# A change to a kernel

A Trainium2 kernel in Tile. Each change is traced through the code before it is run; then its result is given, and at the end why.

## The inputs

From the reference program:

~~~python
D_MODEL = 1024
BATCH = 1
SEQ = 1024
DEPTH = 2
DEC_BATCH = 1
DEC_SEQ = 64
PAST_LEN = 256
CHUNK = 64
N_MIXERS = 2
N_ATTN = (DEPTH + 1) // 2
N_HGRN = DEPTH // 2
N_HEADS = 16
N_KV = 4
HEAD_DIM = 64
GROUP = N_HEADS // N_KV
ROT_DIM = HEAD_DIM // 4
ROPE_THETA = 500000.0
WINDOW = 128
WIN_CHUNKS = WINDOW // CHUNK
Q_DIM = N_HEADS * HEAD_DIM
KV_DIM = N_KV * HEAD_DIM
HG_EXPAND = 128
HG_HEADS = D_MODEL // HG_EXPAND
HG_DK = HG_EXPAND
HG_DV = D_MODEL // HG_HEADS
HG_F = HG_HEADS * HG_DK
D_FF = 4 * D_MODEL
EPS = 1e-5
kernel_name = "hybrid_swa_sink_hgrn2_stream_step"
_drawn_inputs = setup_inputs
def setup_inputs(seed: int = 0) -> dict:
    key = jax.random.key(seed)
    ks = jax.random.split(key, 20)
    f32 = jnp.float32
    def nrm(k, shape, scale):
        return jax.random.normal(k, shape, f32) * scale
    cache_rows = min(WINDOW, PAST_LEN)
    return {
        "x_prompt": nrm(ks[0], (BATCH, SEQ, D_MODEL), 1.0),
        "x_sample": nrm(ks[1], (DEC_BATCH, DEC_SEQ, D_MODEL), 1.0),
        "cache_k": nrm(ks[2], (N_ATTN, DEC_BATCH, cache_rows, N_KV, HEAD_DIM), 1.0),
        "cache_v": nrm(ks[3], (N_ATTN, DEC_BATCH, cache_rows, N_KV, HEAD_DIM), 1.0),
        "state_s": nrm(ks[4], (N_HGRN, DEC_BATCH, HG_HEADS, HG_DK, HG_DV), 0.5),
        "mixer_norm": 1.0 + nrm(ks[5], (DEPTH, D_MODEL), 0.01),
        "mlp_norm": 1.0 + nrm(ks[6], (DEPTH, D_MODEL), 0.01),
        "attn_w_qkv": nrm(ks[7], (N_ATTN, D_MODEL, Q_DIM + 2 * KV_DIM), D_MODEL ** -0.5),
        "attn_w_o": nrm(ks[8], (N_ATTN, Q_DIM, D_MODEL), Q_DIM ** -0.5),
        "attn_sinks": nrm(ks[9], (N_ATTN, N_HEADS), 0.5),
        "hgrn_w_in": nrm(ks[10], (N_HGRN, D_MODEL, 2 * HG_F + 2 * D_MODEL), D_MODEL ** -0.5),
        "hgrn_lb": nrm(ks[11], (N_HGRN, HG_F), 1.0),
        "hgrn_out_norm": 1.0 + nrm(ks[12], (N_HGRN, HG_DV), 0.01),
        "hgrn_w_o": nrm(ks[13], (N_HGRN, D_MODEL, D_MODEL), D_MODEL ** -0.5),
        "mlp_w_up": nrm(ks[14], (DEPTH, D_MODEL, D_FF), D_MODEL ** -0.5),
        "mlp_w_down": nrm(ks[15], (DEPTH, D_FF, D_MODEL), D_FF ** -0.5),
        "final_norm": 1.0 + nrm(ks[16], (D_MODEL,), 0.01),
    }
def setup_inputs(seed=0):
    import zlib
    import numpy as np
    out = dict(_drawn_inputs(seed))
    spreads = {}
    factors = {'state_s': 7.595,
     'mixer_norm': 5.296,
     'mlp_norm': 4.599,
     'attn_sinks': 8.0,
     'hgrn_out_norm': 8.0,
     'final_norm': 5.687}
    for name, (base, spread) in spreads.items():
        noise = np.random.default_rng([zlib.crc32(name.encode()), seed]).standard_normal(out[name].shape)
        drawn = base * np.exp(spread * noise) if base else spread * noise
        out[name] = __import__('jax').numpy.asarray(drawn.astype(out[name].dtype))
    for name, factor in factors.items():
        out[name] = (out[name] * factor).astype(out[name].dtype)
    return out
~~~

## The kernel

This version passes the check below. Parts that the changes do not touch are left out, as marked.

~~~python
import math
from contextlib import ExitStack
import concourse.bass as bass
import concourse.tile as tile
from concourse import mybir
from concourse.masks import make_identity
F32 = mybir.dt.float32
F32R = mybir.dt.float32r
U8 = mybir.dt.uint8
BF16 = mybir.dt.bfloat16
AF = mybir.ActivationFunctionType
ALU = mybir.AluOpType
AX = mybir.AxisListType
PSUM = bass.MemoryType.PSUM
P = 128
D = 1024
KT = D // P
TP = 1024
TS = 64
T = TP + TS
CH64 = ((0, 384), (384, 384), (768, 320))
CH3 = ((0, 364), (364, 362), (726, 362))
CHF = ((0, 416), (416, 416), (832, 256))
CH4 = ((0, 272), (272, 272), (544, 272), (816, 272))
TH = T // 2
GROUPS = (4, 8, 6, 8, 6)
NH = 16
NKV = 4
HD = 64
NF = 32
EPS = 1e-5
NLEV = 5
NA = 6
class Trunk:
    def __init__(self, ctx, tc, A, O):
        self.ctx, self.tc, self.nc, self.A, self.O = ctx, tc, tc.nc, A, O
        nc = self.nc
        self.cp = ctx.enter_context(tc.tile_pool(name="const", bufs=1))
        self.wp = ctx.enter_context(tc.tile_pool(name="weights", bufs=2))
        cp = self.cp
        nc.scalar.preload_act_table_set("natural_log_exp_and_others")
        self.queue = nc.sync
        self.xp = [None] * 4
        self.xh = [cp.tile([P, T], F32R, name=f"xh{k}") for k in range(KT)]
        self.xl = [cp.tile([P, T], F32R, name=f"xl{k}") for k in range(KT)]
        self.ident = cp.tile([P, P], F32, name="ident")
        self.ones = cp.tile([P, P], F32, name="ones")
        self.eps = cp.tile([P, 1], F32, name="eps")
        self.gains = cp.tile([P, 5, KT], F32, name="gains")
        nc.sync.dma_start(self.gains[:], A["gains"])
    def new_norm(self):
        self.due = {0, 1, 2}
        self.ss = self.rstd = self.cp.tile([P, T], F32, name="ss", tag="ss")
    def pair(self, p, dt=F32):
        return self.cp.tile([P, 2, T], dt, name=f"pair{p}", tag=f"pair{p}")
    def x(self, k):
        return self.xp[k // 2][:, k % 2, :]
    def consts(self):
        nc = self.nc
        make_identity(nc, self.ident[:])
        nc.vector.memset(self.ones[:], 1.0)
        nc.vector.memset(self.eps[:], EPS)
    def weight(self, src, n=8, into=None):
        w = []
        for a in range(0, n, 4):
            b = min(4, n - a)
            raw = self.wp.tile([P, 4, P], F32, name="raw", tag="raw", bufs=3)
            self.queue.dma_start(raw[:, :b, :], src[:, a:a + b, :])
            w += self.parts(raw[:, :b, :], into and [t[:, a:a + b, :] for t in into])
        return w
    def parts(self, raw, into=None):
        nc = self.nc
        n = raw.shape[1]
        hi, lo = into or (self.wp.tile([P, 4, P], F32R, name=f"w{t}", tag=f"w{t}", bufs=4)[:, :n, :]
                          for t in ("hi", "lo"))
        nc.scalar.copy(hi, raw)
        nc.vector.tensor_sub(lo, raw, hi.bitcast(F32))
        return [(hi[:, k, :], lo[:, k, :]) for k in range(n)]
    def product(self, w, ins, c, ps=None):
        nc = self.nc
        s, n = self.CH[c]
        ps = ps or self.bank()
        last = len(ins) - 1
        for i, ((wh, wl), (ih, il)) in enumerate(zip(w, ins)):
            nc.tensor.matmul(ps[:, :n], wh, ih[:, s:s + n], start=i == 0, stop=False)
            nc.tensor.matmul(ps[:, :n], wh, il[:, s:s + n], start=False, stop=False)
            nc.tensor.matmul(ps[:, :n], wl, ih[:, s:s + n], start=False, stop=i == last)
        return ps[:, :n], s, n
    def scaled(self, c):
        if c in self.due:
            self.due.remove(c)
            self.norm_scale(c)
    def banks(self, ctx, name, n):
        self.mm = ctx.enter_context(self.tc.tile_pool(name=name, bufs=n, space=PSUM))
    def bank(self):
        return self.mm.tile([P, 512], F32, name="mm", tag="mm")
    def xin(self):
        return [(self.xh[k], self.xl[k]) for k in range(KT)]
    def scale_part(self, gi, k, c):
        nc = self.nc
        s, n = self.CH[c]
        x = self.x(k)[:, s:s + n]
        g = self.gains[:, gi, k:k + 1]
        nc.scalar.activation(self.xh[k][:, s:s + n], x, AF.Copy, scale=g)
        nc.vector.scalar_tensor_tensor(self.xl[k][:, s:s + n], x, g, self.xh[k][:, s:s + n].bitcast(F32),
                                       ALU.mult, ALU.subtract)
    def square_part(self, k, c, sq=None, engine=None):
        nc = self.nc
        s, n = self.CH[c]
        x = self.x(k)[:, s:s + n]
        if k == 0:
            nc.scalar.activation(self.ss[:, s:s + n], x, AF.Square)
        else:
            sq = sq or self.small(n, k % 2)
            nc.scalar.activation(sq[:, :n], x, AF.Square)
            return (engine or nc.vector).tensor_add(self.ss[:, s:s + n], self.ss[:, s:s + n], sq[:, :n])
    def small(self, n, i):
        if n <= 8:
            return self.wp.tile([P, 8], F32, name="s", tag=f"s{i}", bufs=1)
        if n <= 384:
            return self.wp.tile([P, 384], F32, name="n", tag=f"n{i}", bufs=1)
        return self.big.tile([P, 512], F32, name="m", tag=f"m{i}", bufs=1)
    def inv_root(self, out, ps, n, dim):
        nc = self.nc
        v, y = self.small(n, 0), self.small(n, 1)
        nc.scalar.activation(out, ps, AF.Ln, bias=self.eps[:, 0:1], scale=1.0 / dim)
        nc.vector.tensor_scalar(v[:, :n], ps, 1.0 / dim, EPS, ALU.mult, ALU.add)
        nc.scalar.activation(out, out, AF.Exp, scale=-0.5)
        nc.scalar.activation(y[:, :n], out, AF.Square)
        nc.vector.tensor_mul(y[:, :n], y[:, :n], v[:, :n])
        nc.vector.tensor_scalar(y[:, :n], y[:, :n], -0.5, 1.5, ALU.mult, ALU.add)
        nc.vector.tensor_mul(out, out, y[:, :n])
    def norm_scale(self, c):
        nc = self.nc
        s, n = self.CH[c]
        ps = self.bank()
        nc.tensor.matmul(ps[:, :n], self.ones[:], self.ss[:, s:s + n], start=True, stop=True)
        self.inv_root(self.rstd[:, s:s + n], ps[:, :n], n, D)
    def split(self, k, c):
        nc = self.nc
        s, n = self.CH[c]
        nc.scalar.copy(self.xh[k][:, s:s + n], self.x(k)[:, s:s + n])
        nc.vector.tensor_sub(self.xl[k][:, s:s + n], self.x(k)[:, s:s + n], self.xh[k][:, s:s + n].bitcast(F32))
    def attention(self):
        nc, tc, A, O = self.nc, self.tc, self.A, self.O
        with ExitStack() as ctx:
            ap = ctx.enter_context(tc.tile_pool(name="attn", bufs=1))
            self.CH = CH64
            self.banks(ctx, "mmA", 3)
            psA = ctx.enter_context(tc.tile_pool(name="psA", bufs=1, space=PSUM))
            self.xp = [self.pair(p) for p in range(4)]
            self.queue = nc.gpsimd
            wv = [self.weight(A["w_qkv"][0])]
            for c, (s, n) in enumerate(self.CH):
                for h in range(4):
                    nc.sync.dma_start(self.xp[h][:, :, s:s + n], A["x"][:, 2 * h:2 * h + 2, s:s + n])
                if c == 0:
                    wv.append(self.weight(A["w_qkv"][1]))
            self.consts()
            self.new_norm()
            vt = ap.tile([P, 2, T], F32, name="vt", tag="qs", bufs=2)
            ps = []
            for c in range(3):
                for k in range(KT):
                    self.scale_part(0, k, c)
                for t in range(2):
                    b = psA.tile([P, 512], F32, name="v", tag=("sc", "pt")[c - 1], bufs=2) if c else None
                    ps.append(self.product(wv[t], self.xin(), c, b)[0])
            for c in range(3):
                for k in range(KT):
                    self.square_part(k, c, k and ap.tile([P, 384], F32, name="sq", tag=f"t{k % 2}", bufs=3))
# ... lines 172 to 175 left out
            sink = ap.tile([P, 8], F32, name="sink")
            nsink = ap.tile([P, 8], F32, name="nsink")
# ... lines 178 to 185 left out
            vtok = ap.tile([P, 10, 256], F32, name="vtok")
            nc.vector.memset(vtok[0:64, 9, :], 0.0)
            nc.sync.dma_start(vtok[:, 8, :], A["cache_v"])
            ptts = self.cp.tile([P, T], F32, name="ptts", tag="ss")
            ptts = [ptts[:, 384 * u:384 * u + 384].rearrange("p (n t) -> p n t", t=P) for u in range(2)]
            pbuf = [ap.tile([P, 2, 384], F32, name=f"p{i}") for i in range(2)]
            vone = [ap.tile([P, 2, 64], F32, name=f"vone{i}") for i in range(3)]
            for t in pbuf + vone:
                nc.gpsimd.memset(t[:], 0.0)
            def values(t):
                nc.sync.dma_start(O["v"][t], vt[:, t, TP - 128:T])
                for b in range(0, 9, 4):
                    pt = psA.tile([P, 4, P], F32, name="pt", tag="pt", bufs=2)
                    if b < 8:
                        for i in range(4):
                            nc.tensor.transpose(pt[:, i, :], vt[:, t, (b + i) * P:(b + i + 1) * P], self.ident[:])
                        nc.scalar.copy(vtok[:, b:b + 4, t * P:(t + 1) * P], pt[:])
                    else:
                        nc.tensor.transpose(pt[:, 0, :], vt[:, t, T - P:T], self.ident[:])
                        nc.scalar.copy(vtok[64:, 9, t * P:(t + 1) * P], pt[64:, 0, :])
            kd = [ap.tile([P, 1216], F32, name=f"kd{g}") for g in range(NKV)]
            for g in range(NKV):
                nc.sync.dma_start(kd[g][:, T:], A["cache_k"][g])
            def rope(pa, pb, place):
                wa, wb = self.weight(A["w_qkv"][pa]), self.weight(A["w_qkv"][pb])
                for c in range(3):
                    ps, s, n = self.product(wa, self.xin(), c)
                    t0 = ap.tile([P, 384], F32, name="t0", tag="t0", bufs=3)[:, :n]
                    t1 = ap.tile([P, 384], F32, name="t1", tag="t1", bufs=3)[:, :n]
# ... lines 215 to 218 left out
                    for half, (u, tab_, op) in enumerate(((t0, sr, ALU.subtract), (t1, cr, ALU.add))):
                        t2 = ap.tile([P, 384], F32, name="t2", tag="t2", bufs=2)[:, :n]
# ... lines 221 to 224 left out
            def place_k(half, u, s, n):
                for j in range(NKV):
                    src = u[32 * j:32 * j + 32, :]
                    for r in (32 * half, 64 + 32 * half):
                        (nc.gpsimd if r < 64 else nc.sync).dma_start(kd[j][r:r + 32, s:s + n], src)
                if s + n == T:
                    nc.sync.dma_start(O["k"][half], u[:, TP - 128 - s:n])
# ... lines 232 to 234 left out
            def q_group(g, qs):
                qs.append(ap.tile([P, 17, 2, 64], F32, name="qs", tag="qs", bufs=2))
                def place_q(half, u, s, n):
                    for j in range(4):
                        src = u[32 * j:32 * j + 32, :].rearrange("p (c t) -> p c t", t=64)
                        r = 64 * (j // 2) + 32 * half
                        dst = qs[0][r:r + 32, s // 64:(s + n) // 64, j % 2, :]
                        (nc.gpsimd if g == 0 and r >= 64 else nc.sync).dma_start(dst, src)
                yield from rope(4 + 2 * g, 5 + 2 * g, place_q)
            def heads(g, qs):
                o = self.xp[g] = self.pair(g)
                def scores(m):
# ... lines 247 to 253 left out
                    nmax = ap.tile([P, 2, 2], F32, name="nmax", tag="nmax", bufs=3)
                    den = ap.tile([P, 2, 2], F32, name="den", tag="den", bufs=3)
                    es = ap.tile([P, 2, 2], F32, name="es", tag="es", bufs=3)
                    ps = [psA.tile([P, 2, 256], F32, name="sc", tag="sc", bufs=2) for u in range(2)]
# ... lines 258 to 287 left out
                def values_(m, cs, ni, nu, den, pb):
                    kts = range(0 if 0 < m < 8 else 1, 3)
                    for u in range(2):
                        pt = psA.tile([P, 4, P], F32, name="pt", tag="pt", bufs=2)
# ... lines 292 to 294 left out
                    po = psA.tile([P, 2, 2, 128], F32, name="po", tag="po")
                    dv = slice(g * 64, g * 64 + 64)
                    for u in range(2):
                        def term(kt, out, v, start, stop):
                            nc.tensor.matmul(out, ptts[u][:, kt, :], v, start=start, stop=stop)
# ... lines 300 to 309 left out
                    ob = ap.tile([P, 4, 64], F32, name="ob", tag="ob")
# ... lines 311 to 313 left out
                    pq = psA.tile([P, 4, 128], F32, name="pq", tag="po")
# ... lines 315 to 327 left out
            def drain(g):
                for _ in g:
                    pass
            def mixed(main, fill, num):
                acc = 0.0
                for _ in main:
                    acc += num
                    while acc >= 1.0:
                        acc -= 1.0
                        next(fill, None)
                drain(fill)
            qs = [[] for _ in range(NKV)]
            drain(q_group(0, qs[0]))
            for g in range(3):
                mixed(heads(g, qs[g]), q_group(g + 1, qs[g + 1]), 6 / 18)
            out = self.mix_out(A["w_oa"], A["x"])
            next(out)
            mixed(heads(3, qs[3]), out, 12 / 18)
            self.queue = nc.sync
    def mix_out(self, wa, res):
        nc = self.nc
        def take(p):
            for k in (2 * p, 2 * p + 1):
                for c in range(3):
                    self.split(k, c)
            self.xp[p] = self.pair(p)
            nc.sync.dma_start(self.xp[p][:], res[:, 2 * p:2 * p + 2, :])
        for p in range(3):
            take(p)
        yield
        for d in range(NA):
            w = self.weight(wa[d], 6)
            for c in range(3):
                self.mix_acc(w, self.xin()[:6], d, c)
                yield
        take(3)
    def mix_acc(self, w, ins, d, c):
        ps, s, n = self.product(w, ins, c)
        self.nc.vector.tensor_add(self.x(d)[:, s:s + n], self.x(d)[:, s:s + n], ps)
    def mix_rest(self, wa, wb, op):
        self.new_norm()
        ins = self.xin()
        def squares(k):
            for c in range(4):
                self.square_part(k, c, engine=self.nc.gpsimd if k < NA else None)
        for d in range(NA):
            if d % 4 == 0:
                w = self.weight(wb[:, 2 * d:min(2 * NA, 2 * d + 8), :], min(8, 2 * (NA - d)))
            self.CH = CH64
            for c in range(3):
                self.mix_acc(w[2 * (d % 4):2 * (d % 4) + 2], ins[6:], d, c)
            self.CH = CH4
            squares(d)
            if d % 2:
                op.first(d // 2)
        ws = [self.weight(wa[d]) for d in range(NA, KT)]
        for c in range(4):
            for d in range(NA, KT):
                self.mix_acc(ws[d - NA], ins, d, c)
        op.first(3)
        for d in range(NA, KT):
            squares(d)
        op.rest()
    def recurrence(self):
        nc, tc, A, O = self.nc, self.tc, self.A, self.O
        with ExitStack() as ctx:
            hp = ctx.enter_context(tc.tile_pool(name="hgrn", bufs=1))
            self.CH = CH64
            self.banks(ctx, "mmB", 3)
            pb = ctx.enter_context(tc.tile_pool(name="psB", bufs=4, space=PSUM))
            def bank(shape):
                return pb.tile(shape, F32, name="pb", tag="pb")
            lb = hp.tile([P, 8], F32, name="lb")
            om = hp.tile([P, 8], F32, name="om")
            on = hp.tile([P, 1], F32, name="on")
            masks = hp.tile([P, 512], U8, name="masks")
            reset = hp.tile([P, T], BF16, name="reset")
            mf = hp.tile([P, 512], F32, name="mf", tag="tmp", bufs=2)
            nc.sync.dma_start(mf[:], A["masks"])
            nc.vector.tensor_copy(masks[:], mf[:])
            mlev = [masks[:, 64 * i:64 * i + 64] for i in range(NLEV + 1)]
# ... lines 409 to 419 left out
            sct = [hp.tile([P, 9, P], F32, name=f"sct{i}") for i in range(1)]
            for t in sct:
                nc.gpsimd.memset(t[:], 0.0)
            for p in range(4):
                nc.sync.dma_start(self.xd[:, 2 * p:2 * p + 2, :], self.xp[p][:])
                self.xp[p] = None
            def sig(out, z, sign):
                nc.scalar.activation(out, z, AF.Exp, scale=-sign)
                nc.scalar.activation(out, out, AF.Ln, bias=1.0)
                nc.scalar.activation(out, out, AF.Exp, scale=-1.0)
            def proj(piece):
                w = self.weight(A["w_in"][piece])
                z = hp.tile([P, T], F32, name="z", tag="z", bufs=3)
                for c in range(3):
                    ps, s, n = self.product(w, self.xin(), c)
                    self.scaled(c)
                    nc.vector.tensor_mul(z[:, s:s + n], ps, self.rstd[:, s:s + n])
                return z
            def tmp():
                return hp.tile([P, T], F32, name="tmp", tag="tmp", bufs=2)
            def gates(h):
                r = {}
                z = proj(8 + h)
                r["f"] = f = hp.tile([P, T], F32, name="f", tag="f")
                bk = self.pair(3) if h % 2 else hp.tile([P, 2, T], F32, name="bk", tag="bk")
                r["b"], r["kk"] = b, kk = bk[:, 0, :], bk[:, 1, :]
                o_, l_ = om[:, h:h + 1], lb[:, h:h + 1]
                sig(f[:], z[:], 1.0)
                nc.vector.tensor_scalar(f[:], f[:], o_, l_, ALU.mult, ALU.add)
                t = tmp()
                nc.scalar.activation(t[:], f[:], AF.Ln)
                nc.vector.tensor_tensor_scan(b, reset[:], t[:], 0.0, ALU.mult, ALU.add)
                sig(kk, z[:], -1.0)
                nc.vector.tensor_scalar(kk, kk, o_, None, ALU.mult)
                z = proj(h)
                r["q"] = q = hp.tile([P, 9, 192], F32, name="q", tag="q", bufs=2)
                t = tmp()
                sig(t[:], z[:], 1.0)
                nc.vector.tensor_mul(q[:, :8, :P], z[:, :TP].rearrange("p (n t) -> p n t", t=P),
                                     t[:, :TP].rearrange("p (n t) -> p n t", t=P))
                nc.vector.tensor_mul(q[:, 8, :64], z[:, TP:], t[:, TP:])
                nc.vector.tensor_mul(q[:, :8, P:], q[:, :8, 1:P:2],
                                     f[:, :TP].rearrange("p (n t) -> p n t", t=P)[:, :, 1::2])
                nc.vector.tensor_mul(q[:, 8, 64:96], q[:, 8, 1:64:2], f[:, TP + 1::2])
                z = proj(16 + h)
                r["v"] = v = hp.tile([P, 9, P], F32, name="v", tag="v", bufs=2)
                for b0 in range(0, 9, 4):
                    pt = pb.tile([P, 4, P], F32, name="pv", tag="pv", bufs=1)
                    if b0 < 8:
                        for i in range(4):
                            nc.tensor.transpose(pt[:, i, :], z[:, (b0 + i) * P:(b0 + i + 1) * P], self.ident[:])
                        nc.scalar.copy(v[:, b0:b0 + 4, :], pt[:])
                    else:
                        nc.tensor.transpose(pt[:64, 0, :], z[:, TP:], self.ident[:])
                        nc.scalar.copy(v[:64, 8, :], pt[:64, 0, :])
                z = proj(24 + h)
                r["g"] = z
                t = tmp()
                sig(t[:], z[:], 1.0)
                nc.vector.scalar_tensor_tensor(z[:], z[:], on[:, 0:1], t[:], ALU.mult, ALU.mult)
                return r
            def mix(h, r):
# ... lines 482 to 536 left out
                eb = hp.tile([P, 17], F32, name="eb", tag="eb", bufs=2)
# ... lines 538 to 559 left out
                kt = hp.tile([P, 9, P], F32, name="kt", tag="kt", bufs=1)
# ... lines 561 to 569 left out
                st = hp.tile([P, 11, P], F32, name="st", tag="st", bufs=1)
# ... lines 571 to 587 left out
            def tail(h, sc, v, q, st, g):
                p = h // 2
                if h % 2 == 0:
                    self.xp[p] = self.pair(p) if h < 6 else hp.tile([P, 2, T], F32, name="o", tag="bk")
                ov = self.x(h)
                for b0 in range(0, 9, 3):
                    po = bank([P, 3, P])
                    q2 = hp.tile([P, 3], F32, name="hss", tag="hss", bufs=2)
                    rows = P if b0 < 6 else 64
                    if b0 == 6:
                        nc.vector.memset(q2[64:, 2:3], 1.0)
                    for i in range(3):
                        n = b0 + i
                        cn = P if n < 8 else 64
                        r_ = slice(0, cn)
                        nc.tensor.matmul(po[r_, i, :], sc[r_, n, :cn], v[r_, n, :], start=True, stop=n == 0)
                        if n:
                            nc.tensor.matmul(po[r_, i, :], q[:, n, :cn], st[:, n, :],
                                             start=False, stop=True)
                        sq = self.wp.tile([P, 384], F32, name="hsq", tag="n1", bufs=1)[:, :P]
                        nc.scalar.activation(sq[r_, :], po[r_, i, :], AF.Square, accum_out=q2[r_, i:i + 1])
                    rs = hp.tile([P, 3], F32, name="hrs", tag="hrs", bufs=2)
                    self.inv_root(rs[:], q2[:], 3, P)
                    on_ = self.wp.tile([P, 384], F32, name="hon", tag="n0", bufs=1).rearrange("p (n t) -> p n t", t=P)
                    pt = po
                    for i in range(3):
                        n = b0 + i
                        cn = P if n < 8 else 64
                        r_ = slice(0, cn)
                        nc.scalar.activation(on_[r_, i, :], po[r_, i, :], AF.Copy, scale=rs[r_, i:i + 1])
                        nc.tensor.transpose(pt[:, i, :cn], on_[r_, i, :], self.ident[r_, :cn])
                    w = min(384, T - b0 * P)
                    c = slice(b0 * P, b0 * P + w)
                    nc.vector.tensor_mul(ov[:, c], pt[:].rearrange("p n t -> p (n t)")[:, :w], g[:, c])
            for h in range(8):
                r = gates(h)
                tail(h, *mix(h, r))
            for _ in self.mix_out(A["hw_oa"], self.xd):
                pass
    def operands(self, gi, ep, up):
        nc = self.nc
        eh, el = ([ep.tile([P, T], F32R, name=f"e{t}{i}", tag=f"e{t}{i}") for i in range(6)] for t in "hl")
        B = {}
        for p in range(4):
            B["b11", p] = eh[p], el[p], 0
            B["t2", p] = eh[p], el[p], 1
            B["t4", p] = eh[4 + p // 2], el[4 + p // 2], p % 2
            B["t3", p] = self.xh[p], self.xl[p], 0
            B["b21", p] = self.xh[p], self.xl[p], 1
            B["t1", p] = self.xh[4 + p], self.xl[4 + p], 0
            B["b22", p] = self.xh[4 + p], self.xl[4 + p], 1
        B = {k: (h[:, TH * i:TH * i + TH], l[:, TH * i:TH * i + TH]) for k, (h, l, i) in B.items()}
        d1 = [None] * 4
        def tt():
            return up.tile([P, TH], F32, name="tt", tag="tt", bufs=3)[:]
        def quarter(p, i, j):
            return self.xp[p][:, i, TH * j:TH * j + TH], self.gains[:, gi, 2 * p + i:2 * p + i + 1]
        def scaled(dst, x, g):
            hi, lo = dst
            nc.scalar.activation(hi, x, AF.Copy, scale=g)
            nc.vector.scalar_tensor_tensor(lo, x, g, hi.bitcast(F32), ALU.mult, ALU.subtract)
        def plain(dst, x):
            hi, lo = dst
            nc.scalar.copy(hi, x)
            nc.vector.tensor_sub(lo, x, hi.bitcast(F32))
        class Ops:
            def __getitem__(_, k):
                return B[k]
            def first(_, p):
                (x11, ga), (x12, _a), (x21, gb), (x22, _b) = (quarter(p, i, j) for i in range(2) for j in range(2))
                scaled(B["b11", p], x11, ga)
                d1[p] = up.tile([P, TH], F32, name="d1", tag="d1", bufs=4)[:]
                nc.vector.tensor_sub(d1[p], x12, x11)
                g22, t2, t4 = tt(), tt(), tt()
                nc.scalar.activation(g22, x22, AF.Copy, scale=gb)
                nc.vector.scalar_tensor_tensor(t2, d1[p], ga, g22, ALU.mult, ALU.subtract)
                plain(B["t2", p], t2)
                nc.vector.scalar_tensor_tensor(t4, x21, gb, t2, ALU.mult, ALU.add)
                plain(B["t4", p], t4)
            def rest(_):
                for p in range(4):
                    (x12, ga), (x22, gb) = quarter(p, 0, 1), quarter(p, 1, 1)
                    g22, t3 = tt(), tt()
                    nc.scalar.activation(g22, x22, AF.Copy, scale=gb)
                    nc.vector.scalar_tensor_tensor(t3, x12, ga, g22, ALU.mult, ALU.subtract)
                    plain(B["t3", p], t3)
                for p in range(4):
                    scaled(B["t1", p], d1[p], quarter(p, 0, 0)[1])
                for p in range(4):
                    scaled(B["b21", p], *quarter(p, 1, 0))
                for p in range(4):
                    scaled(B["b22", p], *quarter(p, 1, 1))
        return Ops()
    def up(self, ctx, layer, op, up):
        nc = self.nc
        pu = ctx.enter_context(self.tc.tile_pool(name=f"pu{layer}", bufs=4, space=PSUM))
        def acc():
            return pu.tile([P, 2, 512], F32, name="pu", tag="pu")[:, :, :TH // 2]
        def cols(t):
            return t.rearrange("p (c n) -> p c n", c=2)
        for j in range(2):
            out, ps = self.rstd[:, TH * j:TH * j + TH], acc()
            for c in range(2):
                nc.tensor.matmul(ps[:, c, :], self.ones[:], cols(out)[:, c, :], start=True, stop=True)
            v, y = (up.tile([P, TH], F32, name="tt", tag="tt", bufs=3)[:] for i in range(2))
            nc.vector.tensor_scalar(cols(v), ps, 1.0 / D, EPS, ALU.mult, ALU.add)
            nc.scalar.activation(cols(out), ps, AF.Ln, bias=self.eps[:, 0:1], scale=1.0 / D)
            nc.scalar.activation(out, out, AF.Exp, scale=-0.5)
            nc.scalar.activation(y, out, AF.Square)
            nc.vector.tensor_mul(y, y, v)
            nc.vector.tensor_scalar(y, y, -0.5, 1.5, ALU.mult, ALU.add)
            nc.vector.tensor_mul(out, out, y)
        for p in range(4):
            nc.sync.dma_start(self.xk[layer][:, 2 * p:2 * p + 2, :], self.xp[p][:])
        work = [self.pair(p).rearrange("p a (b n) -> p (a b) n", b=2) for p in range(4)]
        self.xp = [None] * 4
        turn = {}
        def room(name):
            i = turn[name] = turn.get(name, -1) + 1
            if name == "y":
                return work[2 + i // 4 % 2][:, i % 4, :]
            j = 2 * ("s1", "s2", "s3", "c").index(name) + i % 2
            return work[j // 4][:, j % 4, :]
        def mul(ps, w, name, more=False):
            for p in range(4):
                (wh, wl), (ih, il) = w[p], op[name, p]
                for c in range(2):
                    for i, (a, b) in enumerate(((wh, ih), (wh, il), (wl, ih))):
                        nc.tensor.matmul(ps[:, c, :], a, cols(b)[:, c, :], start=not more and p == i == 0,
                                         stop=p == 3 and i == 2, skip_group_check=True)
        def finish(t, j, a):
            y = room("y")
            r = self.rstd[:, TH * j:TH * j + TH]
            nc.vector.scalar_tensor_tensor(cols(y), a, 0.0, cols(r), ALU.max, ALU.mult)
            nc.scalar.activation(y, y, AF.Square)
            nc.sync.dma_start(self.yk[layer][t, :, TH * j:TH * j + TH], y)
        def plus(name, ps, b):
            t = cols(room(name))
            nc.vector.tensor_tensor(t, ps, b, ALU.add)
            return t
        for m in range(NF // 2):
            ta, tb = 2 * m, 2 * m + 1
            def raw(t, i, pool):
                r = pool.tile([P, 4, P], F32, name="raw", tag="raw", bufs=3)
                nc.sync.dma_start(r[:], self.A["w_up"][layer, t, i])
                return r[:]
            def diff(tag, n, f, a, b):
                t = up.tile([P, TH], F32, name=tag, tag=tag, bufs=n)[:, :4 * P].rearrange("p (k n) -> p k n", k=4)
                f(t, a, b)
                return t
            add, sub = nc.vector.tensor_add, nc.vector.tensor_sub
            a11 = raw(ta, 0, self.wp)
            b1, b2, b3, b4 = (acc() for i in range(4))
            mul(b1, self.parts(a11), "b11")
            s1 = cols(room("s1"))
            nc.scalar.copy(s1, b1)
            a21, a22 = raw(tb, 0, self.wp), raw(tb, 1, up)
            q1 = diff("d1", 4, add, a21, a22)
            q2 = diff("d1", 4, sub, a11, q1)
            mul(b2, self.parts(q2), "t2")
            s2 = plus("s2", b2, s1)
            q3 = diff("tt", 3, sub, a21, a11)
            mul(b3, self.parts(q3), "t3")
            s3 = plus("s3", b3, s2)
# ... lines 752 to 755 left out
            finish(ta, 0, b1)
            mul(b3, self.parts(a22), "t4", True)
            finish(tb, 0, plus("c", b3, s2))
            q4 = diff("tt", 3, add, a12, q2)
            mul(b4, self.parts(q4), "b22", True)
            finish(ta, 1, plus("c", b4, s2))
    def down(self, ctx, layer, final, ep):
        nc, tc, A = self.nc, self.tc, self.A
        self.banks(ctx, f"pd{layer}", 8)
        hp = ctx.enter_context(tc.tile_pool(name=f"down{layer}", bufs=1))
        self.CH = CH3
        def hidden(t, hh, hl):
            y = hp.tile([P, T], F32, name="yl", tag="yl", bufs=2)
            nc.sync.dma_start(y[:], self.yk[layer][t])
            nc.scalar.copy(hh[:], y[:])
            nc.vector.tensor_sub(hl[:], y[:], hh[:].bitcast(F32))
            return hh, hl
        def normed(c, ks):
            s, n = self.CH[c]
            for k in ks:
                y = hp.tile([P, 416], F32, name="y", tag="y", bufs=4)
                nc.vector.scalar_tensor_tensor(y[:, :n], self.x(k)[:, s:s + n], self.gains[:, 4, k:k + 1],
                                               self.rstd[:, s:s + n], ALU.mult, ALU.mult)
                nc.sync.dma_start(self.O["y"][:, k, s:s + n], y[:, :n])
        k0 = 0
        for g, n in enumerate(GROUPS):
            last = g == len(GROUPS) - 1
            hs = []
            for i in range(n):
                if g % 2:
                    h = self.xh[i], self.xl[i]
                else:
                    h = (ep.tile([P, T], F32R, name=f"e{t}{i}", tag=f"e{t}{i}") for t in "hl")
# ... lines 789 to 793 left out
            if last:
                self.new_norm()
            def part(d, into=None):
                return self.weight(A["w_down"][layer, d, :, k0:k0 + n, :], n, into)
            if last and final:
                self.CH, self.big = CHF, hp
                order = (6, 7, 0, 1, 2, 3, 4, 5)
                ws = {d: part(d, [t[i][:, :n * P].rearrange("p (n t) -> p n t", t=P) for t in (self.xh, self.xl)])
                      for d, i in zip(range(KT), order)}
                for c in range(3):
                    for d in range(KT):
                        self.mix_acc(ws[d], hs, d, c)
                        done = self.square_part(d, c)
                    self.scaled(c)
                    normed(c, (range(KT), range(3), ())[c])
                with tc.issue_after(done.ins):
                    normed(1, range(3, KT))
                    normed(2, range(KT))
                return
            for d in range(KT):
                w = part(d)
                for c in range(3):
                    self.mix_acc(w, hs, d, c)
                if last:
                    for c in range(3):
                        self.scale_part(2, d, c)
                        if d:
                            self.square_part(d - 1, c)
            k0 += n
        for c in range(3):
            self.square_part(KT - 1, c)
    def mlp(self, layer, wa, wb, final):
        tc = self.tc
        with ExitStack() as ctx:
            ep = ctx.enter_context(tc.tile_pool(name=f"mlp{layer}", bufs=1))
            with ExitStack() as c2:
                up = c2.enter_context(tc.tile_pool(name=f"up{layer}", bufs=1))
                with ExitStack() as c3:
                    self.banks(c3, f"mr{layer}", 3)
                    op = self.operands(1 + 2 * layer, ep, up)
                    self.mix_rest(wa, wb, op)
                with ExitStack() as c3:
                    self.up(c3, layer, op, up)
            with ExitStack() as c2:
                self.down(c2, layer, final, ep)
    def run(self):
        A = self.A
        self.attention()
        self.mlp(0, A["w_oa"], A["w_ob"], False)
        self.recurrence()
        self.mlp(1, A["hw_oa"], A["hw_ob"], True)
_PERM = list(range(0, 8)) + list(range(16, 40)) + list(range(8, 16)) + list(range(40, 64))
def _masks():
    import numpy as np
    m = np.zeros((P, 512), np.float32)
    s = np.arange(P)
    for lev in range(NLEV + 1):
        h = 32 >> lev
        for c in range(64):
            seg = c // h
            m[:, lev * 64 + c] = (s // (2 * h) == seg) & (s % (2 * h) < h)
    m[:, 384:] = np.eye(P)
    return m
def _rope():
    import numpy as np
    pos = np.concatenate([np.arange(TP), 256 + np.arange(TS)]).astype(np.float32)
    inv = (500000.0 ** (-(np.arange(8, dtype=np.float64) * 2.0) / 16.0)).astype(np.float32)
    ang = (pos[:, None] * inv[None, :]).astype(np.float32).astype(np.float64)
    c = np.ones((32, T), np.float32)
    s = np.zeros((32, T), np.float32)
    c[:8] = np.cos(ang).T
    s[:8] = np.sin(ang).T
    return np.stack([np.tile(c, (4, 1)), np.tile(s, (4, 1))], axis=1)
def _pieces(w, cols):
    import numpy as np
    w = w[:, cols]
    k, n = w.shape
    return np.ascontiguousarray(w.reshape(k // P, P, n // P, P).transpose(2, 1, 0, 3))
def _wo(w):
    import numpy as np
    p = w.reshape(KT, P, KT, P).transpose(2, 1, 0, 3)
    b = p[:NA, :, 6:, :].transpose(1, 0, 2, 3).reshape(P, 2 * NA, P)
    return np.ascontiguousarray(p), np.ascontiguousarray(b)
def layout(i):
    import numpy as np
    a = {}
    x = np.concatenate([i["x_prompt"][0], i["x_sample"][0]], axis=0)
    a["x"] = x.T.reshape(KT, P, T).transpose(1, 0, 2)
    cols = list(range(1280, 1536))
    for part in (0, 1):
        cols += [1024 + 64 * j + d for j in range(NKV) for d in _PERM[32 * part:32 * part + 32]]
    for g in range(NKV):
        for part in (0, 1):
            cols += [64 * (4 * g + j) + d for j in range(4) for d in _PERM[32 * part:32 * part + 32]]
    a["w_qkv"] = _pieces(i["attn_w_qkv"][0], cols)
    rows = []
    for g in range(NKV):
        for e in range(2):
            rows += [64 * (4 * g + e) + d for d in range(64)] + [64 * (4 * g + 2 + e) + d for d in range(64)]
    a["w_oa"], a["w_ob"] = _wo(i["attn_w_o"][0][rows])
    a["hw_oa"], a["hw_ob"] = _wo(i["hgrn_w_o"][0])
    a["w_in"] = _pieces(i["hgrn_w_in"][0], slice(None))
    a["w_up"] = i["mlp_w_up"].reshape(2, 4, 2, P, NF, P).transpose(0, 4, 2, 3, 1, 5)
    a["w_down"] = i["mlp_w_down"].reshape(2, NF, P, KT, P).transpose(0, 3, 2, 1, 4)
    a["gains"] = np.stack([i["mixer_norm"][0], i["mlp_norm"][0], i["mixer_norm"][1], i["mlp_norm"][1],
                           i["final_norm"]]).reshape(5, KT, P).transpose(2, 0, 1)
    a["sinks"] = np.repeat(i["attn_sinks"][0].reshape(8, 2).T, 64, axis=0)
    ck = i["cache_k"][0, 0][:, :, _PERM].transpose(1, 2, 0)
    a["cache_k"] = np.concatenate([ck, ck], axis=1)
    a["cache_v"] = i["cache_v"][0, 0].reshape(P, 256)
    a["rope"] = _rope()
    a["masks"] = _masks()
    a["lb"] = i["hgrn_lb"][0].reshape(8, P).T
    a["out_norm"] = i["hgrn_out_norm"][0].reshape(P, 1)
    a["state"] = i["state_s"][0, 0].transpose(1, 0, 2)
    a["tail"] = np.stack([i["cache_k"][0, 0, 64:].reshape(64, 256), i["cache_v"][0, 0, 64:].reshape(64, 256)])
    return {k: np.ascontiguousarray(v) for k, v in a.items()}
OUTS = {"y": (P, KT, T), "k": (2, P, 192), "v": (2, P, 192), "s": (8, P, 2, P), "tail": (2, 64, 256)}
def restore(r):
# ... lines 913 to 922 left out
    return (c(y[None, :TP]), c(y[None, TP:]), c(k[None, None, :128]), c(v[None, None, :128]), c(s[0][None, None]),
            c(ks[None, None]), c(vs[None, None]), c(s[1][None, None]))
def build(tc, A, O, xd, xk, yk):
    nc = tc.nc
    with ExitStack() as ctx:
        t = Trunk(ctx, tc, A, O)
        t.xd, t.xk, t.yk = xd, xk, yk
        t.nc.gpsimd.dma_start(O["tail"], A["tail"])
        t.run()
def kernel(**inputs):
# ... lines 933 to 937 left out
    A = {k: nc.dram_tensor("in_" + k, a.shape, mybir.dt.from_np(a.dtype), kind="ExternalInput").ap()
         for k, a in arrays.items()}
    O = {k: nc.dram_tensor("out_" + k, s, F32, kind="ExternalOutput").ap() for k, s in OUTS.items()}
    xd = nc.dram_tensor("x_keep", (P, KT, T), F32, kind="Internal").ap()
    xk = [nc.dram_tensor(f"x_mlp{l}", (P, KT, T), F32, kind="Internal").ap() for l in range(2)]
    yk = [nc.dram_tensor(f"y_mlp{l}", (NF, P, T), F32, kind="Internal").ap() for l in range(2)]
# ... lines 944 to 948 left out
~~~

## The check

Each version is built for the chip and then run in the instruction-level simulator with its race detector on. The run must end, and the outputs must be finite and agree with the reference within bounds. A version can fail by a data race, a semaphore race, a deadlock, NaN or inf, wrong values, a read of memory that it has not written, or a refusal by the build. The simulator fills memory that was never written with NaN and refuses most reads of bytes that still belong to an earlier tile. Tile gives a tile its slot at its first write; tiles of one tag take their slots in the order in which the code first writes them, while other ready work may be reordered; a deadlock over slots is found when the kernel is built.

## Change 1, to the kernel above

~~~diff
--- before.py
+++ after.py
@@ -31,12 +31,12 @@
 EPS = 1e-5
 NLEV = 5
 NA = 6
+NB = 2
 class Trunk:
     def __init__(self, ctx, tc, A, O):
         self.ctx, self.tc, self.nc, self.A, self.O = ctx, tc, tc.nc, A, O
         nc = self.nc
         self.cp = ctx.enter_context(tc.tile_pool(name="const", bufs=1))
-        self.wp = ctx.enter_context(tc.tile_pool(name="weights", bufs=2))
         cp = self.cp
         nc.scalar.preload_act_table_set("natural_log_exp_and_others")
         self.queue = nc.sync
@@ -62,17 +62,22 @@
         nc.vector.memset(self.eps[:], EPS)
     def weight(self, src, n=8, into=None):
         w = []
+        if into is None and self.wn == 8:
+            into = self.wtiles()
         for a in range(0, n, 4):
             b = min(4, n - a)
             raw = self.wp.tile([P, 4, P], F32, name="raw", tag="raw", bufs=3)
             self.queue.dma_start(raw[:, :b, :], src[:, a:a + b, :])
             w += self.parts(raw[:, :b, :], into and [t[:, a:a + b, :] for t in into])
         return w
+    def weights(self, ctx, name, n):
+        self.wp, self.wn = ctx.enter_context(self.tc.tile_pool(name=name, bufs=1)), n
+    def wtiles(self):
+        return [self.wp.tile([P, self.wn, P], F32R, name=f"w{t}", tag=f"w{t}", bufs=16 // self.wn) for t in ("hi", "lo")]
     def parts(self, raw, into=None):
         nc = self.nc
         n = raw.shape[1]
-        hi, lo = into or (self.wp.tile([P, 4, P], F32R, name=f"w{t}", tag=f"w{t}", bufs=4)[:, :n, :]
-                          for t in ("hi", "lo"))
+        hi, lo = into or (t[:, :n, :] for t in self.wtiles())
         nc.scalar.copy(hi, raw)
         nc.vector.tensor_sub(lo, raw, hi.bitcast(F32))
         return [(hi[:, k, :], lo[:, k, :]) for k in range(n)]
@@ -144,6 +149,7 @@
     def attention(self):
         nc, tc, A, O = self.nc, self.tc, self.A, self.O
         with ExitStack() as ctx:
+            self.weights(ctx, "wA", 8)
             ap = ctx.enter_context(tc.tile_pool(name="attn", bufs=1))
             self.CH = CH64
             self.banks(ctx, "mmA", 3)
@@ -340,11 +346,11 @@
             drain(q_group(0, qs[0]))
             for g in range(3):
                 mixed(heads(g, qs[g]), q_group(g + 1, qs[g + 1]), 6 / 18)
-            out = self.mix_out(A["w_oa"], A["x"])
+            out = self.mix_out(A["w_oa"], A["x"], NA)
             next(out)
             mixed(heads(3, qs[3]), out, 12 / 18)
             self.queue = nc.sync
-    def mix_out(self, wa, res):
+    def mix_out(self, wa, res, na):
         nc = self.nc
         def take(p):
             for k in (2 * p, 2 * p + 1):
@@ -355,7 +361,7 @@
         for p in range(3):
             take(p)
         yield
-        for d in range(NA):
+        for d in range(na):
             w = self.weight(wa[d], 6)
             for c in range(3):
                 self.mix_acc(w, self.xin()[:6], d, c)
@@ -364,33 +370,43 @@
     def mix_acc(self, w, ins, d, c):
         ps, s, n = self.product(w, ins, c)
         self.nc.vector.tensor_add(self.x(d)[:, s:s + n], self.x(d)[:, s:s + n], ps)
-    def mix_rest(self, wa, wb, op):
+    def mix_rest(self, wa, wb, op, na):
         self.new_norm()
         ins = self.xin()
-        def squares(k):
-            for c in range(4):
-                self.square_part(k, c, engine=self.nc.gpsimd if k < NA else None)
-        for d in range(NA):
-            if d % 4 == 0:
-                w = self.weight(wb[:, 2 * d:min(2 * NA, 2 * d + 8), :], min(8, 2 * (NA - d)))
+        def squares(k, cs=range(4)):
+            for c in cs:
+                self.square_part(k, c, engine=self.nc.gpsimd if k < 6 else None)
+        for d in range(6):
+            if d >= na:
+                w = self.weight(wa[d])
+            elif d % 4 == 0:
+                w = self.weight(wb[:, 2 * d:min(2 * na, 2 * d + 8), :], min(8, 2 * (na - d)))
             self.CH = CH64
             for c in range(3):
-                self.mix_acc(w[2 * (d % 4):2 * (d % 4) + 2], ins[6:], d, c)
+                if d < na:
+                    self.mix_acc(w[2 * (d % 4):2 * (d % 4) + 2], ins[6:], d, c)
+                else:
+                    self.mix_acc(w, ins, d, c)
             self.CH = CH4
             squares(d)
             if d % 2:
                 op.first(d // 2)
-        ws = [self.weight(wa[d]) for d in range(NA, KT)]
-        for c in range(4):
-            for d in range(NA, KT):
-                self.mix_acc(ws[d - NA], ins, d, c)
-        op.first(3)
-        for d in range(NA, KT):
-            squares(d)
+        ws = [self.weight(wa[d]) for d in (6, 7)]
+        for j in range(2):
+            for c in (2 * j, 2 * j + 1):
+                for d in (6, 7):
+                    self.mix_acc(ws[d - 6], ins, d, c)
+            if j:
+                op.first(3)
+            for d in (6, 7):
+                squares(d, (2 * j, 2 * j + 1))
+            for c in (2 * j, 2 * j + 1):
+                self.norm_scale(c)
         op.rest()
     def recurrence(self):
         nc, tc, A, O = self.nc, self.tc, self.A, self.O
         with ExitStack() as ctx:
+            self.weights(ctx, "wB", 8)
             hp = ctx.enter_context(tc.tile_pool(name="hgrn", bufs=1))
             self.CH = CH64
             self.banks(ctx, "mmB", 3)
@@ -430,8 +446,11 @@
             def proj(piece):
                 w = self.weight(A["w_in"][piece])
                 z = hp.tile([P, T], F32, name="z", tag="z", bufs=3)
+                ready = [self.product(w, self.xin(), 0)]
                 for c in range(3):
-                    ps, s, n = self.product(w, self.xin(), c)
+                    if c < 2:
+                        ready.append(self.product(w, self.xin(), c + 1))
+                    ps, s, n = ready[c]
                     self.scaled(c)
                     nc.vector.tensor_mul(z[:, s:s + n], ps, self.rstd[:, s:s + n])
                 return z
@@ -622,7 +641,7 @@
             for h in range(8):
                 r = gates(h)
                 tail(h, *mix(h, r))
-            for _ in self.mix_out(A["hw_oa"], self.xd):
+            for _ in self.mix_out(A["hw_oa"], self.xd, NB):
                 pass
     def operands(self, gi, ep, up):
         nc = self.nc
@@ -657,7 +676,7 @@
                 (x11, ga), (x12, _a), (x21, gb), (x22, _b) = (quarter(p, i, j) for i in range(2) for j in range(2))
                 scaled(B["b11", p], x11, ga)
                 d1[p] = up.tile([P, TH], F32, name="d1", tag="d1", bufs=4)[:]
-                nc.vector.tensor_sub(d1[p], x12, x11)
+                nc.gpsimd.tensor_sub(d1[p], x12, x11)
                 g22, t2, t4 = tt(), tt(), tt()
                 nc.scalar.activation(g22, x22, AF.Copy, scale=gb)
                 nc.vector.scalar_tensor_tensor(t2, d1[p], ga, g22, ALU.mult, ALU.subtract)
@@ -669,7 +688,8 @@
                     (x12, ga), (x22, gb) = quarter(p, 0, 1), quarter(p, 1, 1)
                     g22, t3 = tt(), tt()
                     nc.scalar.activation(g22, x22, AF.Copy, scale=gb)
-                    nc.vector.scalar_tensor_tensor(t3, x12, ga, g22, ALU.mult, ALU.subtract)
+                    nc.scalar.activation(t3, x12, AF.Copy, scale=ga)
+                    nc.gpsimd.tensor_sub(t3, t3, g22)
                     plain(B["t3", p], t3)
                 for p in range(4):
                     scaled(B["t1", p], d1[p], quarter(p, 0, 0)[1])
@@ -685,18 +705,6 @@
             return pu.tile([P, 2, 512], F32, name="pu", tag="pu")[:, :, :TH // 2]
         def cols(t):
             return t.rearrange("p (c n) -> p c n", c=2)
-        for j in range(2):
-            out, ps = self.rstd[:, TH * j:TH * j + TH], acc()
-            for c in range(2):
-                nc.tensor.matmul(ps[:, c, :], self.ones[:], cols(out)[:, c, :], start=True, stop=True)
-            v, y = (up.tile([P, TH], F32, name="tt", tag="tt", bufs=3)[:] for i in range(2))
-            nc.vector.tensor_scalar(cols(v), ps, 1.0 / D, EPS, ALU.mult, ALU.add)
-            nc.scalar.activation(cols(out), ps, AF.Ln, bias=self.eps[:, 0:1], scale=1.0 / D)
-            nc.scalar.activation(out, out, AF.Exp, scale=-0.5)
-            nc.scalar.activation(y, out, AF.Square)
-            nc.vector.tensor_mul(y, y, v)
-            nc.vector.tensor_scalar(y, y, -0.5, 1.5, ALU.mult, ALU.add)
-            nc.vector.tensor_mul(out, out, y)
         for p in range(4):
             nc.sync.dma_start(self.xk[layer][:, 2 * p:2 * p + 2, :], self.xp[p][:])
         work = [self.pair(p).rearrange("p a (b n) -> p (a b) n", b=2) for p in range(4)]
@@ -735,7 +743,8 @@
                 t = up.tile([P, TH], F32, name=tag, tag=tag, bufs=n)[:, :4 * P].rearrange("p (k n) -> p k n", k=4)
                 f(t, a, b)
                 return t
-            add, sub = nc.vector.tensor_add, nc.vector.tensor_sub
+            adder = nc.vector if m else nc.gpsimd
+            add, sub = adder.tensor_add, adder.tensor_sub
             a11 = raw(ta, 0, self.wp)
             b1, b2, b3, b4 = (acc() for i in range(4))
             mul(b1, self.parts(a11), "b11")
@@ -765,10 +774,10 @@
         hp = ctx.enter_context(tc.tile_pool(name=f"down{layer}", bufs=1))
         self.CH = CH3
         def hidden(t, hh, hl):
-            y = hp.tile([P, T], F32, name="yl", tag="yl", bufs=2)
-            nc.sync.dma_start(y[:], self.yk[layer][t])
-            nc.scalar.copy(hh[:], y[:])
-            nc.vector.tensor_sub(hl[:], y[:], hh[:].bitcast(F32))
+            y = hl[:].bitcast(F32)
+            nc.sync.dma_start(y, self.yk[layer][t])
+            nc.scalar.copy(hh[:], y)
+            nc.vector.tensor_sub(hl[:], y, hh[:].bitcast(F32))
             return hh, hl
         def normed(c, ks):
             s, n = self.CH[c]
@@ -804,8 +813,10 @@
                     for d in range(KT):
                         self.mix_acc(ws[d], hs, d, c)
                         done = self.square_part(d, c)
-                    self.scaled(c)
-                    normed(c, (range(KT), range(3), ())[c])
+                        if c and d == 2:
+                            self.scaled(c - 1)
+                            normed(c - 1, (range(KT), range(3))[c - 1])
+                self.scaled(2)
                 with tc.issue_after(done.ins):
                     normed(1, range(3, KT))
                     normed(2, range(KT))
@@ -822,16 +833,17 @@
             k0 += n
         for c in range(3):
             self.square_part(KT - 1, c)
-    def mlp(self, layer, wa, wb, final):
+    def mlp(self, layer, wa, wb, na, final):
         tc = self.tc
         with ExitStack() as ctx:
+            self.weights(ctx, f"w{layer}", 4)
             ep = ctx.enter_context(tc.tile_pool(name=f"mlp{layer}", bufs=1))
             with ExitStack() as c2:
                 up = c2.enter_context(tc.tile_pool(name=f"up{layer}", bufs=1))
                 with ExitStack() as c3:
-                    self.banks(c3, f"mr{layer}", 3)
+                    self.banks(c3, f"mr{layer}", 8)
                     op = self.operands(1 + 2 * layer, ep, up)
-                    self.mix_rest(wa, wb, op)
+                    self.mix_rest(wa, wb, op, na)
                 with ExitStack() as c3:
                     self.up(c3, layer, op, up)
             with ExitStack() as c2:
@@ -839,9 +851,9 @@
     def run(self):
         A = self.A
         self.attention()
-        self.mlp(0, A["w_oa"], A["w_ob"], False)
+        self.mlp(0, A["w_oa"], A["w_ob"], NA, False)
         self.recurrence()
-        self.mlp(1, A["hw_oa"], A["hw_ob"], True)
+        self.mlp(1, A["hw_oa"], A["hw_ob"], NB, True)
 _PERM = list(range(0, 8)) + list(range(16, 40)) + list(range(8, 16)) + list(range(40, 64))
 def _masks():
     import numpy as np
@@ -869,10 +881,10 @@
     w = w[:, cols]
     k, n = w.shape
     return np.ascontiguousarray(w.reshape(k // P, P, n // P, P).transpose(2, 1, 0, 3))
-def _wo(w):
+def _wo(w, na):
     import numpy as np
     p = w.reshape(KT, P, KT, P).transpose(2, 1, 0, 3)
-    b = p[:NA, :, 6:, :].transpose(1, 0, 2, 3).reshape(P, 2 * NA, P)
+    b = p[:na, :, 6:, :].transpose(1, 0, 2, 3).reshape(P, 2 * na, P)
     return np.ascontiguousarray(p), np.ascontiguousarray(b)
 def layout(i):
     import numpy as np
@@ -890,8 +902,8 @@
     for g in range(NKV):
         for e in range(2):
             rows += [64 * (4 * g + e) + d for d in range(64)] + [64 * (4 * g + 2 + e) + d for d in range(64)]
-    a["w_oa"], a["w_ob"] = _wo(i["attn_w_o"][0][rows])
-    a["hw_oa"], a["hw_ob"] = _wo(i["hgrn_w_o"][0])
+    a["w_oa"], a["w_ob"] = _wo(i["attn_w_o"][0][rows], NA)
+    a["hw_oa"], a["hw_ob"] = _wo(i["hgrn_w_o"][0], NB)
     a["w_in"] = _pieces(i["hgrn_w_in"][0], slice(None))
     a["w_up"] = i["mlp_w_up"].reshape(2, 4, 2, P, NF, P).transpose(0, 4, 2, 3, 1, 5)
     a["w_down"] = i["mlp_w_down"].reshape(2, NF, P, KT, P).transpose(0, 3, 2, 1, 4)
~~~

### Trace

1. The hunks in order.
   - `NB = 2` is added, and the shared `weights` pool leaves `__init__`.
   - `weight` draws whole `[P,8,P]` tiles when `wn == 8`. `weights()` and `wtiles()` are new, with tags `whi`/`wlo` and `16 // wn` buffers.
   - `attention`, `recurrence` and `mlp` open `wA`, `wB`, `w0` and `w1`.
   - `mix_out` and `mix_rest` take `na`. `mix_rest` does full products for `d >= na`, splits the last two columns into halves, and calls `norm_scale` on four 272-column chunks. `mr` grows to 8 banks.
   - `proj` issues one product ahead.
   - `d1` and `t3` move to GpSimd, as do the weight sums of `m == 0`.
   - The norm block of `up` is removed.
   - `hidden` loads into `hl` itself, and tag `yl` goes.
   - The final `down` defers `scaled` and `normed`.
   - `_wo` takes `na`.

2. Is `self.wp` set before its first use? `attention` opens `self.weights(ctx, "wA", 8)` before `wv = [self.weight(...)]`. `__init__` and `consts` never touch `wp`. `small` reads it only inside phases that have opened one. Every weight tile held by a generator (`rope`, `mix_out`) is drained inside the `with` of its phase: `mixed` ends in `drain(fill)`. No tile outlives its pool.

3. Weight slots with `wn == 8`: each of `whi` and `wlo` has 2 slots of 8×128×4 = 4096 B, so 8 KiB per tag. The old form was 4 slots of 2048 B, also 8 KiB. `wv` holds 2 tiles, `rope` holds `wa` and `wb`, 2 tiles, and `proj` holds 1. `mix_out` calls `weight(wa[d], 6)`: a=0 fills 0:4, a=4 fills 4:6, and 6 pairs are returned. Columns 6 and 7 of the tile are never read. At most 2 are live, each released by products that precede the next request, so no slot cycle arises here.

4. Slots with `wn == 4`: `into` stays None, and `parts` draws a `[P,4,P]` pair per half, as before. In `mix_rest`, `ws` for d=6 and 7 takes 2+2 = 4 slots of 4, and the d=5 weights are finished by their three `mix_acc` calls. In `parts`, `t[:, :n, :]` matches the raw width. The final `down` passes its own `into` list, which the `into is None` test leaves alone.

5. Does the split at NB=2 cover every term? Layer 1 `mix_out` does d=0,1 over k=0..5.
   - In `mix_rest`, d=0 loads `wb[:, 0:4]` with n = min(8, 4) = 4 and uses `w[0:2]`. d=1 uses `w[2:4]`. Both multiply `ins[6:]`.
   - d=2..5 take `self.weight(wa[d])` with 8 pairs against all 8 inputs. d=4 reaches the `d >= na` branch first, so the `d % 4` branch is not met.
   - d=6,7 use `ws`.
   - `_wo(…, NB)` gives (2,P,2,P) → (P,2,2,P) → (P,4,P), in the order 2d+k.

   For NA=6 the slices are 0:8 and 8:12, as before. The residual in `x(d)` is loaded by `take` for every pair, so d=2..7 have a base to add to.

6. Could `op.first` destroy inputs still needed by later full products? `first` writes `b11`, `t2` and `t4`, all in `eh`/`el`. The xh/xl targets (`t3`, `t1`, `b21`, `b22`) are written only in `op.rest()`, after both halves of the j loop. The input operands stay intact.

7. The norm moved into `mix_rest`. For j=0, chunks 0 and 1 receive d=6,7, and `squares(6, (0,1))` and `squares(7, (0,1))` add them. k=0..5 had added all four chunks earlier. `norm_scale` then reads `ss[:, 0:272]` and `[272:544]`, complete sums. j=1 handles 544:816 and 816:1088. `op.first(3)` sits after its mix, so x(6) and x(7) are complete in all columns.
   - `inv_root` replaces ss in place per chunk, and no later square touches that chunk.
   - `small(272, i)` uses n0 and n1, one slot each. In each half, the squares of d=6 and 7 use the same tags, and each tag's squares finish before that half's v or y is first written in it.
   - The formulas (Ln, Exp, one Newton step) are those of the removed block, so `finish` finds valid `rstd`. No other value came from that block.

8. PSUM in `mr`: 8 banks of 512 fp32. No other PSUM pool is open in `mlp` at that point, and `c3` closes before `pu` takes 4×2 banks. Recurrence stays at 3+4+1 = 8.

9. `proj` and its 3 banks, first call, with `due` = {0,1,2} left by `down(0)`.
   - Product 0 and product 1 take two banks and norm 0 the third. The multiply frees product 0.
   - Product 2 takes a free one. Live are product 1 and product 2, plus norm 1: exactly 3. Norm 0 was read by `inv_root` before this.
   - Would a strict rotation put norm 1 on product 1's bank? Slots come from a free pool, and a free one exists. The last trip holds product 2 and norm 2.

   Later calls need only 2. No deadlock follows.

10. GpSimd operands: `d1[p]`, `x11` and `x12` are fp32 SBUF halves. `t3` is written by ScalarE and then subtracted in place by `nc.gpsimd.tensor_sub(t3, t3, g22)`. Does this touch PSUM, which the Trainium skill's "PSUM — Partial Sum Buffer" forbids to GpSimd? All are SBUF tiles. x12·ga − x22·gb is unchanged in meaning. For m=0 the raw tiles and `d1`/`tt` views are SBUF too, and `q2 = a11 - q1` keeps its argument order. q2 after q1 is a Pool read after a Pool write of the same tile, so a RAW edge is tracked and Tile adds the wait.

11. `hidden`: `y = hl[:].bitcast(F32)`, DMA into y, `nc.scalar.copy(hh[:], y)`, then `tensor_sub(hl[:], y, hh)`. The DMA writes every byte of 128×1088 words before either read. The subtract writes each element over its own source in one instruction with identical patterns, while ScalarE's read is an earlier access of the same tile, so a WAR edge is tracked. The DMA has fp32 on both sides, hence no cast, and is legal on SP. For the `el` tiles this DMA is the first write and gives the slot.
    - One doubt remains: an F32R tile read by matmul now has an additional fp32 writer. Its last writer is still the F32R-output `tensor_sub`, so the matmul operand is rounded. The Trainium skill does not say whether the build inspects every writer.

12. Group reuse in `down`: group 1 loads into `xl[i]`, last read by the `up` matmuls. Group 3 waits for group 1's products, whose weight loads precede in program order. The SP queue therefore has no backward wait. The call lines are left out and are not guessed.

13. Final `down`: at c=1, d=2, `scaled(0)` reads a chunk 0 whose eight squares finished in c=0, then `normed(0, 0..7)`. At c=2, d=2, `scaled(1)` and `normed(1, 0..2)` follow. After the loop come `scaled(2)`, `normed(1, 3..7)` and `normed(2, 0..7)`. All 24 pieces appear once. `done` is from d=7, c=2, non-None since k≠0. Tags m0/m1 are shared by squares and `inv_root`: square 2 uses m0 and ends before v, and square 3 takes m1 after y's last read. x(k) of an earlier chunk is not rewritten later.

14. Space: the per-phase weight pools are no larger than the old permanent one, `yl` (2×4352 B) is gone, and no SBUF tag is added.

15. Weighing: slots, coverage and banks all close. The riskiest new access is the DMA into `hl[:].bitcast(F32)`. It is closed for ordering and values by `nc.vector.tensor_sub(hl[:], y, hh[:].bitcast(F32))`, which rewrites the whole tile as F32R before any matmul. A refusal over the fp32 writer is the main remaining hazard, followed by the tight three-bank `proj`. The forecast is a pass.

Verdict before the run: it passes the check (chance of passing: 80 in 100).

### Result

The version passed the check. It also gave the right result on a Trainium2 chip.

## Why change 1 passed

A near version was refused by the build:

~~~text
ValueError: I-4350: Engine Pool is invalid for TensorScalarPtr instruction. Must be DVE. A scalar_tensor_tensor runs only on the Vector engine (DVE), and the compiler refuses the program. Use nc.vector.scalar_tensor_tensor
  line 850, in run: self.mlp(0, A["w_oa"], A["w_ob"], NA, False)
  line 842, in mlp: self.mix_rest(wa, wb, op, na)
  line 405, in mix_rest: op.rest()
  line 688, in rest: nc.gpsimd.scalar_tensor_tensor(t3, x12, ga, g22, ALU.mult, ALU.subtract)
~~~

From that version to this one:

~~~diff
--- before.py
+++ after.py
@@ -447,6 +447,9 @@
                 w = self.weight(A["w_in"][piece])
                 z = hp.tile([P, T], F32, name="z", tag="z", bufs=3)
-                out = [self.product(w, self.xin(), c) for c in range(3)]
-                for c, (ps, s, n) in enumerate(out):
+                ready = [self.product(w, self.xin(), 0)]
+                for c in range(3):
+                    if c < 2:
+                        ready.append(self.product(w, self.xin(), c + 1))
+                    ps, s, n = ready[c]
                     self.scaled(c)
                     nc.vector.tensor_mul(z[:, s:s + n], ps, self.rstd[:, s:s + n])
@@ -686,5 +689,6 @@
                     g22, t3 = tt(), tt()
                     nc.scalar.activation(g22, x22, AF.Copy, scale=gb)
-                    nc.gpsimd.scalar_tensor_tensor(t3, x12, ga, g22, ALU.mult, ALU.subtract)
+                    nc.scalar.activation(t3, x12, AF.Copy, scale=ga)
+                    nc.gpsimd.tensor_sub(t3, t3, g22)
                     plain(B["t3", p], t3)
                 for p in range(4):
~~~

The place that could most easily break is the Pool work in `rest`. `t3` must be `x12`·`ga` minus `g22`, with `ga` a per-partition operand. The near version did this in one `nc.gpsimd.scalar_tensor_tensor`, and the message refuses it: "Engine Pool is invalid for TensorScalarPtr instruction. Must be DVE". The passing version splits the work. `nc.scalar.activation(t3, x12, AF.Copy, scale=ga)` does the scaling on ScalarE, and `nc.gpsimd.tensor_sub(t3, t3, g22)` is a plain two-tensor subtract on SBUF operands. The deciding rule comes from the message.

The other differing lines are in `proj`. The near version took three products before `self.scaled(0)`. On the first call `due` is {0, 1, 2} and `mmB` has 3 banks, so `norm_scale` would need a fourth. Product 0 is freed only by the `tensor_mul` that reads `rstd`. A slot deadlock is likely there, but the refusal came first, so it is not run. The `ready` form holds two products and one norm at most, which is three banks.

The trace in hindsight. The forecast was right. Step 9 closed the tightest resource: product 0, product 1 and norm 0, then product 1, product 2 and norm 1, three banks each time.

Step 13 is false for one chunk: "square 2 uses m0" and "square 3 takes m1". That holds at c=1. At c=2, n is 256, so `n <= 384` gives n0 and n1. The conclusion stands.

Step 10 tested memory and order but not whether Pool accepts the instruction, which is what the near version failed on. Step 12 rests partly on left-out lines of `down`.

The pass settles step 11's doubt: the build accepts the fp32 DMA writer of `hl`.

To carry over. When elementwise work moves to GpSimd, check that Pool accepts the instruction (by the message, `scalar_tensor_tensor` runs only on the Vector engine), besides checking for PSUM operands. When products are issued ahead, count the banks held at the first call, where the norm still needs one.
